# A change to a kernel

A Trainium2 kernel in raw Bass. Each change is traced through the code before it is run; then its result is given, and at the end why.

## The inputs

From the reference program:

~~~python
D_MODEL = 1024
BATCH = 1
SEQ = 256
DEPTH = 2
POOL_WINDOWS = (2, 4, 8, 16)
N_POOL_GROUPS = len(POOL_WINDOWS)
POOL_WIDTH = D_MODEL // 2
POOL_GROUP = POOL_WIDTH // N_POOL_GROUPS
RET_HEADS = 4
RET_QK_DIM = 64
RET_V_DIM = 128
RET_WIDTH = RET_HEADS * RET_V_DIM
RET_CHUNK = 128
ROPE_BASE = 10000.0
AB_SPLITS = (POOL_WIDTH,
             POOL_WIDTH + RET_HEADS * RET_QK_DIM,
             POOL_WIDTH + 2 * RET_HEADS * RET_QK_DIM,
             POOL_WIDTH + 2 * RET_HEADS * RET_QK_DIM + RET_WIDTH)
AB_IN = POOL_WIDTH + 2 * RET_HEADS * RET_QK_DIM + 2 * RET_WIDTH
AB_OUT_IN = POOL_WIDTH + RET_WIDTH
HGRN_HEADS = 8
HGRN_EXPAND = 128
HGRN_FDIM = HGRN_HEADS * HGRN_EXPAND
HGRN_V_DIM = D_MODEL // HGRN_HEADS
HGRN_CHUNK = 32
C_SPLITS = (HGRN_FDIM, 2 * HGRN_FDIM, 2 * HGRN_FDIM + D_MODEL)
C_IN = 2 * HGRN_FDIM + 2 * D_MODEL
PEER_HEADS = 8
PEER_NKEYS = 128
PEER_EXPERTS = PEER_NKEYS * PEER_NKEYS
PEER_KEY_DIM = 256
PEER_HALF = PEER_KEY_DIM // 2
def setup_inputs(seed=0):
    out = dict(first_inputs(seed))
    for name, value in second_inputs(seed + 1).items():
        if name != "x":
            out[name + "_2"] = value
    return out
def setup_inputs(seed=0):
    import zlib
    import numpy as np
    out = dict(_drawn_inputs(seed))
    spreads = {}
    factors = {'pool_scale': 3.306, 'ret_norm_g': 3.698, 'hgrn_norm_g': 4.118}
    for name, (base, spread) in spreads.items():
        noise = np.random.default_rng([zlib.crc32(name.encode()), seed]).standard_normal(out[name].shape)
        drawn = base * np.exp(spread * noise) if base else spread * noise
        out[name] = jnp.asarray(drawn.astype(out[name].dtype))
    for name, factor in factors.items():
        out[name] = (out[name] * factor).astype(out[name].dtype)
    return out
~~~

## The kernel

This version passes the check below. Parts that the changes do not touch are left out, as marked.

~~~python
from contextlib import ExitStack
import numpy as np
import concourse.bass as bass
from concourse import mybir
F32 = mybir.dt.float32
F32R = mybir.dt.float32r
BF16 = mybir.dt.bfloat16
FP16 = mybir.dt.float16
U32 = mybir.dt.uint32
ALU = mybir.AluOpType
ACT = mybir.ActivationFunctionType
AX = mybir.AxisListType.X
P = 128
D = 1024
DC = D // P
T = 256
NT = T // P
# ... lines 18 to 23 left out
KEYS = 128
# ... lines 25 to 43 left out
SG, SR, SP_ = 4, 6, 64
SH = SG * SR
SW = SH * SP_
DN_ALPHA = 4.0 ** 0.25
# ... lines 48 to 61 left out
class Slab:
    def __init__(self, base, turn=None):
        self.base, self.turn = base, turn
    def __add__(self, n):
        return Slab(self.base + n, self.turn)
    def __sub__(self, n):
        return Slab(self.base - n, self.turn)
    @property
    def slot(self):
        return self.base % SLOTS
    def index(self, less=0):
        n = self.base - less
        return n if self.turn is None else self.turn * SLOTS + n
    def half(self):
        return self.base // 2 if self.turn is None else self.turn // 2 * SLOTS + self.base // 2
    def round(self, times=1, more=0):
        n = (self.base // SLOTS) * times + more
        return n if self.turn is None else self.turn * times + n
class Steps:
    def __init__(self, eng, sem):
        self.eng, self.sem, self.n = eng, sem, 0
    def do(self, ins):
        ins.then_inc(self.sem, 1)
        self.n += 1
    def join(self):
        self.eng.wait_ge(self.sem, self.n)
class Kernel:
    def __init__(self, nc, ctx, dram, out, stages):
# ... lines 90 to 92 left out
        self.count = {}
        for name, n, kind in STREAM:
            if STAGE_OF[name] not in stages:
                continue
            self.count[name] = n
# ... lines 98 to 105 left out
        def ps(name, shape):
            return ctx.enter_context(nc.psum_tensor(name, shape, F32))
        self.sem_names = []
        def sem(name):
            self.sem_names.append(name)
            return ctx.enter_context(nc.semaphore(name))
# ... lines 112 to 117 left out
        self.big = sb("work", [P, KEYS * T])
# ... lines 119 to 121 left out
        self.oh1 = self.oh1_all[:, :, :, :]
        self.pairs = sb("pairs_of_i1_i2", [P, 2, T, 2], FP16)
        self.i1, self.i2 = self.pairs[:, 0, :, :], self.pairs[:, 1, :, :]
        self.oh2_all = sb("gated_onehot_i2", [P, 2, PARTS, GB, EARLY], FP16)
        self.oh2 = self.oh2_all[:, :, :, :, :]
        self.mask2 = sb("mask_i2", [P, GB, EARLY], FP16)
        self.gate_all = sb("pairs_of_gate", [P, 3 * T * 2], FP16)
        self.gate = self.gate_all[:, 0:PARTS * T * 2].rearrange("p (b n t two) -> p b n t two", b=BATCHES, n=PARTS, t=GB)
        self.rest = self.oh2.rearrange("p j n t i -> p (j n t i)")[:, 0:2 * T].bitcast(F32)
        self.neg_i1 = sb("neg_i1", [P, T])
        self.ident = sb("ident", [P, P])
        self.iota_b = sb("iota_fp16", [P, P], FP16)
# ... lines 134 to 140 stand in the diff
        self.used = sem("slab_used")
        self.evac = sem("column_evacuated")
        self.const = sem("ident_loaded")
        self.iota = sem("iota_loaded")
        self.xload = sem("x_loaded")
        self.param = [sem(f"norm_param{i}_loaded") for i in range(3)]
        self.dve_step = sem("dve_step")
        self.act_step = sem("act_step")
# ... lines 149 to 155 stand in the diff
        self.rms_in = sem("rms_input_ready")
        self.meta_ready = sem("meta_normed")
        self.var = sem("variance_ready")
        self.sq = sem("squares_ready")
        self.std = sem("std_ready")
        self.stored = sem("output_stored")
        self.keys = sem("keys_loaded")
        self.meta = sem("meta_loaded")
        self.s_full = sem("scores_full")
        self.s_evac = sem("scores_evacuated")
        self.m_ready = sem("gate_max_subtracted")
# ... lines 167 to 187 left out
    def cols(self, s):
# ... lines 189 to 195 left out
    def rows(self, s, more=0):
# ... lines 197 to 205 left out
    def gate_pass(self, layer, late):
        if late:
            return self.col, EARLY, self.gates_before(layer, 1)
        return self.acc, 0, self.gates_before(layer, 0)
class Waits:
    def __init__(self, eng):
        self.eng, self.seen = eng, {}
    def next(self, sem, n=1):
        self.skip(sem, n)
        self.eng.wait_ge(sem, self.seen[sem.name])
    def skip(self, sem, n):
        self.seen[sem.name] = self.seen.get(sem.name, 0) + n
    def count(self, sem):
        return self.seen.get(sem.name, 0)
G_AT = (0, 2 * D, 4 * D)
NORMED = 6 * D
JUNK = 9 * D
# ... lines 223 to 230 left out
def view(t, at, *shape, p=P):
    n = int(np.prod(shape))
    v = t[0:p, at:at + n]
    if len(shape) == 1:
        return v
    names = "abcd"[:len(shape)]
    sizes = dict(zip(names[1:], shape[1:], strict=True))
    return v.rearrange(f"p ({' '.join(names)}) -> p {' '.join(names)}", **sizes)
class Lay:
    def __init__(self, k, at, end=KEYS * T):
        self.k, self.at, self.end = k, at, end
    def __call__(self, *shape, p=P):
        v = view(self.k.big, self.at, *shape, p=p)
        self.at += int(np.prod(shape))
        assert self.at <= self.end, (self.at, self.end)
# ... lines 246 to 249 left out
def sync_program(k, sp):
    w = Waits(sp)
    def put(name, s, n):
        if s.turn is not None or s.base >= SLOTS:
            sp.wait_ge(k.lo[s.slot], s.round())
        src = k.d[name][:, n, :] if name[0] == "v" else k.d[name][n, :, :]
        sp.dma_start(k.ring[s.slot][:, :], src).then_inc(k.load[s.slot], 16)
    def stream(name, at=0, to=None):
        first = k.first[name]
        to = k.count[name] if to is None else to
# ... lines 260 to 267 left out
    def row(name, dst, i, sem):
        src = k.d[name][i:i + 1, :]
        sp.dma_start(dst, src.to_broadcast([P, src.shape[1]])).then_inc(sem, 16)
    def load(dst, name, i):
        sp.dma_start(dst, k.d[name]).then_inc(k.mload[i], 16)
    def params(stage, between=lambda: None):
        def one_row(src, dst, sem):
            row(*src[:1], dst, src[1], sem)
# ... lines 276 to 279 left out
        def norm(slot, gain, bias=None):
            one_row(gain, view(k.big, G_AT[slot], D), k.param[slot])
            if bias:
                one_row(bias, view(k.big, G_AT[slot] + D, D), k.param[slot])
        if stage == "ab":
            ab = MixAB(k)
            for dst, name in ((ab.cos, "cos"), (ab.sin, "sin"), (ab.count, "pool_count"), (ab.pool_w, "pool_w"),
                              (ab.pool_scale, "pool_scale"), (ab.decay, "ret_decay")):
                one(dst, name, 0)
            one_row(("ret_g", 0), ab.gain, k.mload[0])
# ... lines 290 to 292 left out
        elif stage == "c":
# ... lines 294 to 298 left out
            one(c.gain, "hgrn_g", 1)
# ... lines 300 to 313 left out
    def peer(n):
# ... lines 315 to 317 left out
        if n:
            sp.wait_ge(k.h_part, k.parts_before(f"peer{layer}"))
        keys = view(k.big, KEYT, HP, KEYS)
        for quad in range(4):
            cut = slice(quad * 4, quad * 4 + 4)
# ... lines 323 to 340 left out
    sp.dma_start(view(k.big, JUNK, P), k.d["iota"]).then_inc(k.iota, 16)
# ... lines 342 to 345 left out
    def slab_between():
        nonlocal opened, calls
        calls += 1
        if calls >= 3 and opened < k.count[head]:
# ... lines 350 to 359 left out
    for t in range(NT):
        src = view(k.big, NORMED + t * D, D) if k.stages[-1] in ("s", "peer2") else k.h[:, t, :]
        for half in range(2):
            cut = slice(half * 512, (half + 1) * 512)
            sp.wait_ge(k.h_part, 4 * len(k.stages) - 3 + 2 * t + half)
            sp.dma_start(k.out[t * P:(t + 1) * P, cut], src[:, cut]).then_inc(k.stored, 16)
# ... lines 366 to 370 left out
def gpsimd_program(k, pool):
# ... lines 372 to 378 left out
    def stage(name, count):
        run(name, 0, count // SLOTS)
        some(name, count - count % SLOTS, count)
# ... lines 382 to 386 left out
    for name in k.stages:
        if name[:4] == "peer":
            peer(int(name[4]))
        else:
            for part in PARTS_OF[name]:
# ... lines 392 to 394 left out
                if k.first[part]:
                    stage(part, k.count[part])
                else:
                    some(part, 1, k.count[part])
class Tensor:
# ... lines 400 to 408 left out
    def bank_free(self, s):
        k = self.k
        if s.base >= SLOTS and k.cols_before[s.base - SLOTS + 1]:
            self.pe.wait_ge(k.evac, k.cols(s - (SLOTS - 1)))
    def features(self, s, n=T, fresh=False, at=0, bank=None):
        k = self.k
        bank = k.col[s.slot] if bank is None else bank
# ... lines 416 to 423 left out
        ins.then_inc(k.used, 1)
    def wide(self, s, c, banks, at=0):
        k = self.k
        self.slab_ready(s)
        for t in range(NT):
            cut = slice(at + t * P, at + (t + 1) * P)
            for half in range(2):
                n = slice(half * 512, (half + 1) * 512)
                ins = self.split_matmuls(banks[t * 2 + half][:, :], (k.x_hi[:, c, cut], k.x_lo[:, c, cut]),
                                         (k.w_hi[s.slot][:, n], k.w_lo[s.slot][:, n]), c == 0, c == DC - 1)
        ins.then_inc(k.used, 1)
    def rows(self, s, y_hi, y_lo, start, stop):
        k = self.k
        self.slab_ready(s)
        for t in range(NT):
            for half in range(2):
                cut, n = slice(t * P, (t + 1) * P), slice(half * 512, (half + 1) * 512)
                ins = self.split_matmuls(k.acc[t * 2 + half][:, :], (y_hi[:, cut], y_lo[:, cut]),
                                         (k.w_hi[s.slot][:, n], k.w_lo[s.slot][:, n]), start, stop,
                                         skip_group_check=True)
        ins.then_inc(k.used, 1)
# ... lines 445 to 449 left out
    def transpose_x(self, src, meta, parts, busy):
# ... lines 451 to 457 left out
        for t in range(NT):
            self.keep_busy(busy[t])
            for half in range(2):
                if parts:
                    pe.wait_ge(k.h_part, parts - 4 + 2 * t + half + 1)
                for c in range(4):
                    ins = pe.transpose(k.acc[t * 2 + half][:, c * P:(c + 1) * P],
                                       src[t][:, (4 * half + c) * P:(4 * half + c + 1) * P], k.ident[:, :])
                ins.then_inc(k.xt, 1)
        self.keep_busy(busy[NT])
    def peer(self, layer):
        k, pe, w = self.k, self.pe, self.w
        first = k.first[f"wq{layer}"]
        q = view(k.big, QT, HP, T)
        keys = view(k.big, KEYT, HP, KEYS)
        def scores(quad):
            w.next(k.keys, 16)
            pe.wait_ge(k.evac, k.cols_before[first + 4 * quad + 4])
            for t in range(NT):
                if quad >= 2:
                    w.next(k.s_evac)
                for j in range(4):
                    hp = quad * 4 + j
                    ins = pe.matmul(k.acc[(2 * quad + t) % 4][:, j * KEYS:(j + 1) * KEYS], q[:, hp, t * P:(t + 1) * P],
# ... lines 482 to 499 left out
        for t in range(NT):
            pe.transpose(k.misc[:, t * P:(t + 1) * P], r.i1[t], k.ident[:, :])
            pe.transpose(k.acc[0][:, t * P:(t + 1) * P], r.gate[t], k.ident[:, :])
            ins = pe.transpose(k.acc[0][:, T + t * P:T + (t + 1) * P], r.i2[t], k.ident[:, :])
# ... lines 504 to 506 left out
        def gates(b, late, wait=True):
# ... lines 508 to 551 left out
        self.row_slab(Slab(values), start=True)
# ... lines 553 to 564 left out
    def row_tail(self, end):
        k, pe = self.k, self.pe
        last = end - 1
        self.row_slab(Slab(end - SLOTS))
        def part(n, t, half):
            slot = n % SLOTS
            cut, cols = slice(t * P, (t + 1) * P), slice(half * 512, (half + 1) * 512)
            return self.split_matmuls(k.acc[t * 2 + half][:, :], (k.c_hi[slot][:, cut], k.c_lo[slot][:, cut]),
                                      (k.w_hi[slot][:, cols], k.w_lo[slot][:, cols]), False, n == last,
                                      skip_group_check=True)
        for n in (last - 1, last):
# ... lines 576 to 579 left out
        ins.then_inc(k.tile_full, 1)
        for half in range(2):
            part(last - 1, 1, half).then_inc(*((k.used, 1) if half else (k.half_done, 1)))
            part(last, 1, half).then_inc(*((k.used, 1) if half else (k.tile_full, 1)))
    def row_stage(self, name, count, at=0, to=None):
        for n in range(at, count - SLOTS if to is None else to):
            self.row_slab(Slab(self.k.first[name] + n), n == 0)
        if to is None:
            self.row_tail(self.k.first[name] + count)
def tensor_program(k, pe):
# ... lines 590 to 592 left out
    for name in k.stages:
        if name == "s" or k.after_s(name):
            src = [view(k.big, NORMED + t * D, D) for t in range(NT)]
        else:
            src = [k.h[:, t, :] for t in range(NT)]
        meta = view(k.big, NORMED + 2 * D, D, p=META) if name == "s" else None
        e.transpose_x(src, meta, k.parts_before(name), BUSY[name])
# ... lines 600 to 605 left out
class Scalar:
# ... lines 607 to 609 left out
        self.own = Steps(act, k.act_step)
    def split_lead(self, s):
        k, act = self.k, self.act
        if s.turn is None and s.base >= k.total:
            return
        if s.turn is not None or s.base >= SLOTS:
            act.wait_ge(k.used, s.index(SLOTS - 1))
        act.wait_ge(k.load[s.slot], s.round(16, 16))
        act.activation(k.w_hi[s.slot][:, :], k.ring[s.slot][:, :], ACT.Copy).then_inc(k.hi[s.slot], 1)
    def column(self, s, dst, func=ACT.Copy, n=T, src=None):
        k, act = self.k, self.act
        act.wait_ge(k.used, s.index(-1))
        src = k.col[s.slot][:, 0:n] if src is None else src(k.col[s.slot])
        act.activation(dst, src, func).then_inc(k.evac, 1)
        self.split_lead(s + self.AHEAD)
    def leads(self, first, count):
        for n in range(count):
            self.split_lead(Slab(first + n + self.AHEAD))
    def wide(self, last, parts, sem):
        k, act = self.k, self.act
        act.wait_ge(k.used, last + 1)
        for bank, dst, func in parts:
# ... lines 632 to 635 left out
        self.act.activation(k.x_hi[:, :, 0:META], k.misc[:, 0:DC * META].rearrange("p (c t) -> p c t", c=DC),
                            ACT.Copy).then_inc(k.xhi, 1)
    def lead_x(self, tiles, at=0):
        k, act, w = self.k, self.act, self.w
        for t in tiles:
            for half in range(2):
                w.next(k.xt)
                act.activation(k.x_hi[:, 4 * half:4 * half + 4, at + t * P:at + (t + 1) * P],
                               k.acc[t * 2 + half][:, :].rearrange("p (c t) -> p c t", c=4), ACT.Copy)\
                   .then_inc(k.xhi, 1)
    def std(self, src, dst, bias=0.0):
# ... lines 647 to 665 stand in the diff
        for half in range(2):
            self.w.next(k.rms_in)
            self.square(k.h[:, t, half * 512:(half + 1) * 512], 2 * t + half)
        self.tile_std(t)
    def finish(self, name, end):
        k, act = self.k, self.act
        after = k.stages[k.stages.index(name) + 1:][:1]
        act.activation(k.small[:, 46:47], k.small[:, 47:48], ACT.Sqrt)
        if after == ("s",):
            self.w.next(k.meta, 16)
            self.square(MixS(k).meta, 2 * NT)
            self.tile_std(NT)
        self.split_lead(Slab(end))
        if name in RMS_AFTER:
            for t in range(NT):
                self.tile_squares(t)
            if after:
                self.lead_x([0])
                self.split_lead(Slab(end + 1))
# ... lines 685 to 707 stand in the diff
            self.lead_x(range(NT), at=META)
    def peer(self, layer):
        k, act, w = self.k, self.act, self.w
        first = k.first[f"wq{layer}"]
        q = view(k.big, QT, HP, T)
        scores = view(k.big, SCORES, NT, HP * KEYS)
        def evacuate(quad):
            for t in range(NT):
                w.next(k.s_full)
                act.activation(scores[:, t, quad * 512:(quad + 1) * 512], k.acc[(2 * quad + t) % 4][:, :], ACT.Copy)\
                   .then_inc(k.s_evac, 1)
# ... lines 719 to 723 left out
        act_of = view(k.big, 0, KEYS, T)
# ... lines 725 to 740 left out
        act.activation(k.neg_i1[:, :], k.misc[:, 0:T], ACT.Copy, scale=-1.0).then_inc(k.i1_ready, 1)
# ... lines 742 to 750 left out
        def coef_lead(s):
            act.wait_ge(k.used, s.index(SLOTS - 1))
# ... lines 753 to 758 left out
        def onehots(b):
            act.wait_ge(k.g_full, b.index() + (k.gates_before(layer, 1) - 1))
            for t in range(GB):
                at = bass.ds(b.index() * GB + t, 1)
                act.activation(k.oh1[:, 1, t, :], k.iota_b[:, :], ACT.Abs, bias=k.neg_i1[:, at])\
                   .then_inc(k.oh1_abs, 1)
            act.wait_ge(k.oh1_abs, b.half() * GB + (k.scalar_onehots(layer) + 1) * GB)
            act.activation(k.oh1[:, 1, :, :], k.oh1[:, 1, :, :], ACT.Relu, bias=1.0, scale=-1.0)\
               .then_inc(k.oh1_ready, 1)
        def late(n, i=None):
            s = Slab(values + n + self.AHEAD, i)
            self.split_lead(s)
# ... lines 771 to 786 left out
        self.split_lead(Slab(at))
        coef_lead(Slab(at))
        with act.Fori(0, (VREST - SLOTS) // SLOTS) as i:
            for p in range(1, SLOTS + 1):
                self.split_lead(Slab(at + p, i))
                coef_lead(Slab(at + p, i))
        for n in range(KEYS - (VREST - SLOTS) % SLOTS, KEYS):
            self.split_lead(Slab(values + n))
            coef_lead(Slab(values + n))
class Route:
    def __init__(self, k):
# ... lines 798 to 805 left out
        self.half = lay(HEADS, TOPK).bitcast(U32)
        self.half_b = lay(SELS).bitcast(BF16).rearrange("p (n two) -> p n two", two=2)
        self.sums = [lay(HEADS) for _ in range(NT)]
class Vector:
    def __init__(self, k, dve):
        self.k, self.dve, self.w = k, dve, Waits(dve)
        self.own = Steps(dve, k.dve_step)
# ... lines 813 to 815 left out
        self.dve.tensor_tensor(k.x_lo[:, :, 0:META], k.misc[:, 0:DC * META].rearrange("p (c t) -> p c t", c=DC),
                               k.x_hi[:, :, 0:META].bitcast(F32), ALU.subtract).then_inc(k.x_ready, 1)
    def rest_x(self, at=0, lead=None):
        k, dve, w = self.k, self.dve, self.w
        before = w.count(k.xhi)
        for half in range(2):
            for t in range(NT):
                dve.wait_ge(k.xhi, before + (3 if half == 0 and t else 2 * t + half + 1))
                cut = (slice(None), slice(4 * half, 4 * half + 4), slice(at + t * P, at + (t + 1) * P))
                dve.tensor_tensor(k.x_lo[cut], k.acc[t * 2 + half][:, :].rearrange("p (c t) -> p c t", c=4),
                                  k.x_hi[cut].bitcast(F32), ALU.subtract).then_inc(k.x_ready, 1)
# ... lines 827 to 845 stand in the diff
        self.own.do(dve.reciprocal(k.small[:, 12 + t:13 + t], k.small[:, 8 + t:9 + t]))
        self.own.join()
    def layer_norm(self, slot, last, rms_next):
# ... lines 849 to 893 stand in the diff
            self.rms_norm(0, 2)
            self.mean_square(1)
            self.rest_meta()
            self.rms_norm(1, 2)
        else:
            scale(1, 1)
            self.w.skip(k.h_part, 4)
    def finish_rms(self, name, last):
        slot = 0 if name == "s" else 1
        for t in range(NT):
# ... lines 904 to 910 stand in the diff
    def mean_square(self, t):
        k, dve, own = self.k, self.dve, self.own
        sums = k.small[:, 40 + 2 * t:41 + 2 * t]
        if t < NT:
            self.w.next(k.sq, 2)
            own.do(dve.tensor_tensor(sums, sums, k.small[:, 41 + 2 * t:42 + 2 * t], ALU.add))
            own.join()
        else:
            self.w.next(k.sq)
        dve.tensor_scalar(k.small[:, 4 + t:5 + t], sums, 1.0 / D, RMS_EPS, ALU.mult, ALU.add).then_inc(k.var, 1)
    def rms_norm(self, t, slot):
# ... lines 922 to 925 left out
        for half in range(2):
            cut = slice(half * 512, (half + 1) * 512)
            self.w.next(k.rms_in)
            dve.scalar_tensor_tensor(view(k.big, NORMED + t * D + half * 512, 512), k.h[:, t, cut],
                                     k.small[:, 12 + t:13 + t], view(k.big, G_AT[slot], D)[:, cut],
                                     ALU.mult, ALU.mult).then_inc(k.h_part, 1)
    def norm_meta(self):
# ... lines 933 to 936 left out
        self.dve.scalar_tensor_tensor(view(k.big, NORMED + NT * D, D, p=META), MixS(k).meta,
                                      k.small[0:META, 12 + NT:13 + NT], view(k.big, G_AT[2], D)[0:META, :],
                                      ALU.mult, ALU.mult).then_inc(k.meta_ready, 1)
    def coef_early(self, src, s):
        k, dve = self.k, self.dve
        dve.tensor_copy(k.c_hi[s.slot][:, :], src).then_inc(k.coef_h, 1)
        self.coef_rest(src, s)
    def coef(self, src, s):
        k, dve = self.k, self.dve
        dve.wait_ge(k.used, s.index(SLOTS - 1))
        dve.tensor_copy(k.c_hi[s.slot][:, :], src).then_inc(k.coef_h, 1)
        dve.wait_ge(k.coef_h, k.rows(s, 1))
        dve.tensor_tensor(k.c_lo[s.slot][:, :], src, k.c_hi[s.slot][:, :].bitcast(F32),
                          ALU.subtract).then_inc(k.coef[s.slot], 1)
    def coef_rest(self, src, s):
        k, dve = self.k, self.dve
        dve.wait_ge(k.coef_h, k.rows(s, 1))
        dve.tensor_tensor(k.c_lo[s.slot][:, :], src, k.c_hi[s.slot][:, :].bitcast(F32),
                          ALU.subtract).then_inc(k.coef[s.slot], 1)
    def top16(self, rows, top, index):
        dve, own = self.dve, self.own
# ... lines 958 to 972 left out
    def route(self, t):
        k, dve, own = self.k, self.dve, self.own
        r = Route(k)
        scores = view(k.big, SCORES, NT, HP, KEYS)
        cand = view(k.big, CAND, HEADS, TOPK * TOPK)
# ... lines 978 to 981 left out
        own.do(dve.tensor_tensor(cand.rearrange("p h (a b) -> p h a b", a=TOPK),
                                 halves[:, :, 0, :].unsqueeze(3).to_broadcast(shape),
                                 halves[:, :, 1, :].unsqueeze(2).to_broadcast(shape), ALU.add))
# ... lines 985 to 987 left out
        own.do(dve.tensor_copy(r.sums[t], best[:, :, 0]))
        own.join()
        dve.tensor_tensor(best, best, r.sums[t].unsqueeze(2).to_broadcast([P, HEADS, TOPK]), ALU.subtract)\
           .then_inc(k.m_ready, 1)
        pick = view(k.big, PICK, SELS * TOPK // 2).bitcast(BF16).rearrange("p (n a) -> p n a", a=TOPK)
        heads = pick.rearrange("p (h k) a -> p h k a", k=TOPK)
        pairs = [P, SELS, TOPK // 2, 2]
        for half, dst in enumerate((r.i1[t], r.i2[t])):
# ... lines 996 to 1009 left out
            own.do(dve.tensor_reduce(dst, pick, AX, ALU.add))
            own.join()
    def peer(self, layer):
        k, dve, w, own = self.k, self.dve, self.w, self.own
# ... lines 1014 to 1017 left out
        for t in range(NT):
            w.next(k.e_ready)
            gate = r.gate[t].rearrange("p (h k) -> p h k", h=HEADS)
            own.do(dve.tensor_reduce(r.sums[t], gate, AX, ALU.add))
            own.join()
            own.do(dve.reciprocal(r.sums[t], r.sums[t]))
            own.join()
            dve.tensor_tensor(gate, gate, r.sums[t].unsqueeze(2).to_broadcast([P, HEADS, TOPK]), ALU.mult)\
# ... lines 1026 to 1029 left out
        own.do(dve.tensor_copy(k.i2, k.acc[0][:, T:2 * T].unsqueeze(2).to_broadcast([P, T, 2])))
        left = k.rest.rearrange("p (b t) -> p b t", t=GB)
        own.do(dve.tensor_scalar(k.rest, k.acc[0][:, 0:T], GATE_UNIT, None, ALU.mult))
# ... lines 1033 to 1039 left out
        experts = view(k.big, 0, KEYS, T)
        def onehots(b, late, wait=True):
# ... lines 1042 to 1130 left out
def vector_program(k, dve):
    e = Vector(k, dve)
    e.own.do(dve.memset(k.small[:, :], 1.0))
    e.own.join()
    e.own.do(dve.memset(k.small[:, 49:50], LN_EPS))
    dve.wait_ge(k.iota, 16)
    e.own.do(dve.tensor_copy(k.iota_b[:, :], view(k.big, JUNK, P)))
    dve.wait_ge(k.xload, 16 * NT)
    for name in k.stages:
        e.rest_x(META if name == "s" else 0, lead=Slab(0) if name == k.stages[0] else None)
        if name[:4] == "peer":
            e.peer(int(name[4]))
            last = k.first[f"v{name[4]}"] + KEYS - 1
        else:
            MIXERS[name](k).vector(e)
            last = k.first[f"{name}_out"] + k.count[f"{name}_out"] - 1
        if name in RMS_AFTER:
            e.finish_rms(name, last)
        else:
# ... lines 1150 to 1152 left out
            e.layer_norm({"ab": 0, "c": 2}.get(name, 1), last, before_s)
def scalar_program(k, act):
    e = Scalar(k, act)
    act.wait_ge(k.dve_step, 1)
    for t in range(NT):
        e.lead_x([t])
        e.split_lead(Slab(t))
    e.split_lead(Slab(NT))
    for name in k.stages:
        if name[:4] == "peer":
            e.peer(int(name[4]))
            end = k.first[f"v{name[4]}"] + KEYS
        else:
            MIXERS[name](k).scalar(e)
            end = k.first[f"{name}_out"] + k.count[f"{name}_out"]
            e.leads(k.first[f"{name}_out"] + MIXERS[name].OUT_AHEAD,
                    k.count[f"{name}_out"] - MIXERS[name].OUT_AHEAD - SLOTS)
        e.finish(name, end)
class MixAB:
    HALF = 32
    PAD = 16
    CONSTS = 7
    OUT_AHEAD = 4
    def __init__(self, k):
# ... lines 1177 to 1181 left out
        self.count = lay(POOLG, T)
# ... lines 1183 to 1185 left out
        self.gain = lay(RH * P)
# ... lines 1187 to 1198 left out
        self.var, self.std, self.inv = lay(NT * RH), lay(NT * RH), lay(NT * RH)
        self.y = lay(8, T)
    def tensor(self, e):
# ... lines 1202 to 1214 left out
        for g in range(POOLG):
            ins = pe.matmul(k.acc[g // 2][:, g % 2 * T:(g % 2 + 1) * T], self.pool_w[:, g, :],
# ... lines 1217 to 1221 left out
        for h in range(RH):
            rows = slice(h * self.HALF, (h + 1) * self.HALF)
            for src, to, out in ((0, slice(0, T), slice(0, T)), (1, slice(P, T), slice(T, T + P))):
                for half in range(2):
                    r = self.rot[half]
                    ins = pe.matmul(k.acc[h][:, out], r[rows, 1, src * P:(src + 1) * P], r[rows, 0, to],
# ... lines 1228 to 1233 left out
        for h in range(RH):
            cut = slice(h * P, (h + 1) * P)
# ... lines 1236 to 1252 left out
    def scalar(self, e):
# ... lines 1254 to 1265 left out
        act.activation(k.small[:, 46:47], k.small[:, 47:48], ACT.Sqrt)
        e.std(self.var, self.std)
# ... lines 1268 to 1275 left out
    def vector(self, e):
        k, dve, w, own = self.k, e.dve, e.w, e.own
# ... lines 1278 to 1286 left out
        end = self.PAD + T
        for j in range(POOLG):
            for g in range(j, POOLG):
                at = self.PAD - (2 ** (g + 1) - 2 ** (j + 1))
                src = self.u if j == 0 else self.win[(j - 1) % 2]
                own.do(dve.tensor_tensor(self.win[j % 2][:, g, at:end], src[:, g, at:end],
                                         src[:, g, at - 2 ** j:end - 2 ** j], ALU.add))
            own.join()
            own.do(dve.tensor_tensor(self.pooled[:, j, :], self.win[j % 2][:, j, self.PAD:], self.count[:, j, :],
# ... lines 1296 to 1303 left out
        for n, (half, table) in enumerate(((0, self.cos), (1, self.sin), (1, self.cos), (0, self.sin))):
# ... lines 1305 to 1309 left out
        dve.tensor_tensor(self.rot[1], self.prod[2], self.prod[3], ALU.add).then_inc(m["rope_ready"], 1)
        split(4, 5, 6)
        w.next(m["pool_mixed"])
        for g in range(POOLG):
            ins = dve.tensor_scalar(self.y[:, g, :], k.acc[g // 2][:, g % 2 * T:(g % 2 + 1) * T],
# ... lines 1315 to 1318 left out
        for h in range(RH):
            w.next(m["ret_scores"])
            dve.tensor_tensor(self.probs[:, h, :], k.acc[h][:, 0:3 * P], self.decay[:, h, :], ALU.mult)\
# ... lines 1322 to 1326 left out
        own.do(dve.tensor_tensor(self.g, self.g, self.gain.unsqueeze(1).to_broadcast([P, NT, RH * P]), ALU.mult))
# ... lines 1328 to 1336 left out
        dve.tensor_scalar(self.var, self.mean_var[:, :, 1], LN_EPS, None, ALU.add).then_inc(k.var, 1)
        e.coef(self.y[:, SLOTS, :], Slab(out + SLOTS))
        w.next(k.std)
        own.do(dve.reciprocal(self.inv, self.std))
        own.join()
        for pair in range(2):
# ... lines 1343 to 1348 left out
            cut = slice(2 * pair * P, 2 * (pair + 1) * P)
# ... lines 1350 to 1354 left out
class MixC:
# ... lines 1356 to 1358 left out
    def __init__(self, k):
# ... lines 1360 to 1365 left out
        self.gain = lay(CH)
# ... lines 1367 to 1383 left out
        self.msq, self.var, self.std, self.inv = (lay(NT * CH) for _ in range(4))
# ... lines 1385 to 1390 left out
    def outer_banks(self, t):
        k, gate = self.k, self.k.first["c_gate"]
        spare = [k.col[(gate + n) % SLOTS] for n in (3, 4)]
        return [k.misc, spare[0], *([k.acc[2], k.acc[3]] if t == 0 else [spare[1]])]
# ... lines 1395 to 1399 left out
    def tensor(self, e):
# ... lines 1401 to 1405 left out
        for c in range(DC):
            e.wide(Slab(first + 16 + c), c, k.acc)
# ... lines 1408 to 1415 left out
        for t in range(NT):
            for h in range(CH):
                cut = slice(t * P, (t + 1) * P)
                ins = pe.matmul(self.block(k.acc, t, h), self.f[:, h, cut], self.q[:, h, cut],
# ... lines 1420 to 1425 left out
        for t in range(NT):
            for h in range(CH):
                ins = pe.transpose(self.block(k.acc, t, h), self.b[:, h, t * P:(t + 1) * P], k.ident[:, :])
# ... lines 1429 to 1431 left out
        def intra(t):
            for h in range(CH):
                pe.matmul(self.block(k.acc, t, h), self.probs[:, t, h, :], self.v[:, t, h * P:(h + 1) * P],
                          start=h % 4 == 0, stop=False, skip_group_check=True)
        def outers(group):
# ... lines 1437 to 1440 left out
            for h in range(half * 4, half * 4 + 4):
                for n, bank in zip(self.chunks(t), self.outer_banks(t), strict=True):
                    rows = slice(n % self.PER_TILE * CCH, (n % self.PER_TILE + 1) * CCH)
# ... lines 1444 to 1446 left out
        def cross(group):
            t, half = self.GROUPS[group]
            pe.wait_ge(m["c_state"], self.states_before(group) + len(self.chunks(t)))
            for h in range(half * 4, half * 4 + 4):
                for n in range(max(1, t * self.PER_TILE), (t + 1) * self.PER_TILE):
                    rows = slice(n % self.PER_TILE * CCH, (n % self.PER_TILE + 1) * CCH)
                    ins = pe.matmul(self.block(k.acc, t, h)[rows, :], self.q[:, h, n * CCH:(n + 1) * CCH],
# ... lines 1454 to 1480 left out
    def scalar(self, e):
# ... lines 1482 to 1488 left out
        halves = (slice(0, CH // 2), slice(CH // 2, CH))
# ... lines 1490 to 1494 left out
        def exp(dst, half, ready, scale=1.0):
            act.activation(dst[:, halves[half], :], self.b[:, halves[half], :], ACT.Exp, scale=scale)\
# ... lines 1497 to 1514 left out
        e.wide(first + 16 + DC - 1, [(k.acc[t * 2 + half], self.v[:, t, half * 512:(half + 1) * 512], ACT.Copy)
                                     for t in range(NT) for half in range(2)], m["c_wide"])
        def gates(*ns):
            for n in ns:
                e.column(Slab(first + 24 + n), self.g[:, n, :], ACT.Silu, src=lambda _: self.gate_bank(n)[:, 0:T])
# ... lines 1520 to 1525 left out
        def squares(t):
            w.next(m["c_out"])
            for h in range(CH):
                n = t * CH + h
                ins = act.activation(self.y[:, t, h * P:(h + 1) * P], self.block(k.acc, t, h), ACT.Square,
                                     accum_out=self.msq[:, n:n + 1])
            ins.then_inc(m["c_msq"], 1)
        def std(t):
            cut = slice(t * CH, (t + 1) * CH)
            e.std(self.var[:, cut], self.std[:, cut])
# ... lines 1536 to 1541 left out
    def vector(self, e):
        k, dve, w, own = self.k, e.dve, e.w, e.own
        m = k.m
        before = k.cols_before[k.first["c_in"]]
# ... lines 1546 to 1573 left out
        last = self.b_last.rearrange("p h n -> p (h n)")
# ... lines 1575 to 1585 left out
        for b in range(4):
            w.next(m["c_scores"])
            t, h = divmod(4 * b, CH)
            dve.copy_predicated(self.probs[:, t, h:h + 4, :], self.causal.unsqueeze(1).to_broadcast([P, 4, P]),
                                k.acc[b][:, :].rearrange("p (h c) -> p h c", h=4)).then_inc(m["c_probs"], 1)
        def finish(t):
            cut = slice(t * CH, (t + 1) * CH)
            w.next(m["c_msq"])
            dve.tensor_scalar(self.var[:, cut], self.msq[:, cut], 1.0 / P, LN_EPS, ALU.mult, ALU.add)\
               .then_inc(k.var, 1)
# ... lines 1596 to 1605 left out
        for group, (t, half) in enumerate(self.GROUPS):
# ... lines 1607 to 1631 left out
class MixS:
    XS = SW // P
    CONVS = XS + 2 * SG
    TAPS, SC_TAPS = 4, 3
# ... lines 1636 to 1663 left out
        self.after = lay(P)
        self.dt_bias, self.a_log, self.d_skip = lay(SH), lay(SH), lay(SH)
        self.gain = lay(self.XS)
# ... lines 1667 to 1675 left out
        self.sums = lay(3, NT + 1, SH)
        self.t = [lay(NT + 1, SH) for _ in range(5)]
        self.msq, self.var, self.std, self.inv = (lay(NT * SG) for _ in range(4))
# ... lines 1679 to 1703 left out
    def tensor(self, e):
# ... lines 1705 to 1707 left out
        before = k.cols_before[first]
# ... lines 1709 to 1721 left out
        def gate_slab(s, j):
# ... lines 1723 to 1736 left out
            ins.then_inc(k.used, 1)
# ... lines 1738 to 1858 left out
    def scalar(self, e):
# ... lines 1860 to 1862 left out
        before = k.cols_before[first]
        last = self.TAPS - 1
# ... lines 1865 to 1872 left out
        def last_tap(n):
            act.wait_ge(k.used, first + n + 1)
            if n > SLOTS:
                act.wait_ge(m["s_silu"], n - SLOTS)
            act.activation(self.conv[n % SLOTS], k.col[(first + n) % SLOTS][:, 0:TM], ACT.Copy,
                           scale=self.conv_w[:, n - 1, last:last + 1]).then_inc(m["s_tap"], 1)
        def gate(q):
            for t, bank in enumerate(self.gate_banks(first)):
                if t == 0:
                    w.next(m["s_z"])
                else:
                    act.wait_ge(k.used, first + self.INS + 4 * q + 4)
                act.activation(self.z[:, t, q * 512:(q + 1) * 512], bank[:, :], ACT.Copy).then_inc(m["s_zc"], 1)
        def squares(t):
            w.next(m["s_gated"])
            for g in range(SG):
                ins = act.activation(self.x[:, t, self.group(g)], self.y[:, t, self.group(g)], ACT.Square,
                                     accum_out=self.msq[:, t * SG + g:t * SG + g + 1])
            ins.then_inc(m["s_msq"], 1)
        w.next(k.mload[2], 16 * self.LOADS)
        for n in range(self.SLABS):
            if 2 <= n <= self.INS:
                silu(n - 1)
            if n == 3:
                w.next(m["s_dtb"])
                act.activation(self.a_log, self.a_log, ACT.Exp).then_inc(m["s_exps"], 1)
                act.activation(self.t[1], self.t[0], ACT.Exp, scale=-1.0).then_inc(m["s_exps"], 1)
# ... lines 1900 to 1902 left out
            if n == 8:
                w.next(m["s_diff"])
                act.activation(self.sums, self.sums, ACT.Exp).then_inc(m["s_exp2"], 1)
# ... lines 1906 to 1927 left out
        for g in range(SG):
            for t in range(NT):
                at = t * SG + g
                ins = act.activation(self.y[:, t, self.group(g)], self.y[:, t, self.group(g)], ACT.Copy,
                                     scale=self.inv[:, at:at + 1])
            ins.then_inc(m["s_y"], 1)
        def evacuate(b):
            w.next(m["s_yT"])
            for c in range(2):
                i = 2 * b + c
                ins = act.activation(self.yT[:, i, :], self.banks[b % 4][:, c * T:(c + 1) * T], ACT.Copy,
                                     scale=self.gain[:, i:i + 1])
# ... lines 1940 to 1949 left out
    def per_head(self, s, rows=P):
        return s.unsqueeze(2).to_broadcast([rows, s.shape[1], SP_])
    def vector(self, e):
        k, dve, w, own = self.k, e.dve, e.w, e.own
# ... lines 1954 to 1956 left out
        before = k.cols_before[first]
# ... lines 1958 to 1964 left out
        def conv(n):
            w.next(m["s_tap"])
            out, col, last = self.conv[n % SLOTS], k.col[(first + n) % SLOTS], self.TAPS - 1
# ... lines 1968 to 1996 left out
        def states(g):
# ... lines 1998 to 2004 left out
            dve.tensor_tensor(self.state[:, 1, cut], self.state[:, 1, cut], psum[1], ALU.add).then_inc(m["s_state"], 1)
# ... lines 2006 to 2043 left out
        def add_group(n):
# ... lines 2045 to 2050 left out
            dve.tensor_tensor(y, y, k.misc[:, 0:self.GW], ALU.add).then_inc(m["s_ysum"], 1)
        def short_copy(g):
            at = first + self.GATED + 3 * g
            dve.wait_ge(k.used, at + 1)
            dve.tensor_copy(self.sc_c, k.col[at % SLOTS][:, 0:self.SC_N]).then_inc(k.evac, 1)
        def short_conv(g):
            at = first + self.GATED + 3 * g + 1
            x, y = k.col[at % SLOTS][:, 0:self.SC_N], self.sc_y[:, g, :]
            dve.wait_ge(k.used, at + 1)
# ... lines 2060 to 2069 left out
        def short_gate(g):
            at = first + self.GATED + 3 * g + 2
            dve.wait_ge(k.used, at + 1)
# ... lines 2073 to 2083 left out
        for n in range(self.SLABS + 2):
# ... lines 2085 to 2094 left out
            if n == 4:
# ... lines 2096 to 2098 left out
                dve.tensor_scalar(self.t[2], z, 1.0, None, ALU.add).then_inc(m["s_w"], 1)
# ... lines 2100 to 2158 left out
            if n == self.SILU + 4:
                w.next(m["s_msq"], NT)
                dve.tensor_scalar(self.var, self.msq, 1.0 / self.GW, RMS_EPS, ALU.mult, ALU.add).then_inc(k.var, 1)
# ... lines 2162 to 2164 left out
            if n == 0:
                dve.wait_ge(k.used, first + 1)
# ... lines 2167 to 2169 left out
            if n == self.SLABS:
                w.next(k.std)
                dve.reciprocal(self.inv, self.std).then_inc(k.rms_in, 1)
# ... lines 2173 to 2201 left out
def arrange(inputs):
# ... lines 2203 to 2205 left out
    half = [np.concatenate([np.arange(at + h * 64 + lo, at + h * 64 + lo + 32) for h in range(RH)])
            for lo in (0, 32) for at in (512, 768)]
# ... lines 2208 to 2235 left out
    count = np.arange(1, T + 1)
# ... lines 2237 to 2281 left out
~~~

## The check

Each version is built for the chip and then run in the instruction-level simulator with its race detector on. The run must end, and the outputs must be finite and agree with the reference within bounds. A version can fail by a data race, a semaphore race, a deadlock, NaN or inf, wrong values, a read of memory that it has not written, or a refusal by the build. The simulator fills memory that was never written with NaN and refuses most reads of bytes that still belong to an earlier tile.

## Change 1, to the kernel above

~~~diff
--- before.py
+++ after.py
@@ -134,7 +134,8 @@
         self.small = sb("small", [P, 128])
         self.col = [ps(f"col{i}", [P, 512]) for i in range(SLOTS)]
         self.misc = ps("misc", [P, 512])
-        self.acc = [ps(f"acc{i}", [P, 512]) for i in range(4)]
+        self.acc_all = ps("acc", [P, 4 * 512])
+        self.acc = [self.acc_all[:, i * 512:(i + 1) * 512] for i in range(4)]
         self.load = [sem(f"slab_loaded{i}") for i in range(SLOTS)]
         self.hi = [sem(f"hi_ready{i}") for i in range(SLOTS)]
         self.lo = [sem(f"lo_ready{i}") for i in range(SLOTS)]
@@ -149,7 +150,7 @@
         self.h_part = sem("h_part_ready")
         self.tile_full = sem("tile_summed_in_psum")
         self.half_done = sem("half_of_slab_done")
-        self.mean = sem("mean_ready")
+        self.mean = sem("row_sum_ready")
         self.xt = sem("x_transposed")
         self.xhi = sem("x_hi_ready")
         self.x_ready = sem("x_ready")
@@ -647,19 +648,21 @@
         k, act = self.k, self.act
         self.w.next(k.var)
         act.activation(dst, src, ACT.Sqrt, bias=bias).then_inc(k.std, 1)
-    def centred_squares(self, t):
-        k = self.k
+    def centred_std(self, t):
+        k, act = self.k, self.act
         self.w.next(k.mean)
-        for half in range(2):
-            self.square(k.acc[t * 2 + half][:, :], 2 * t + half, bias=k.small[:, 20 + t:21 + t])
-    def tile_std(self, t, bias=0.0):
-        self.std(self.k.small[:, 4 + t:5 + t], self.k.small[:, 8 + t:9 + t], bias)
-    def square(self, src, n, bias=0.0):
+        self.square(k.h[:, t, :], 2 * t, bias=k.small[:, 16 + t:17 + t], scale=-float(D))
+        act.wait_ge(k.sq, self.w.count(k.sq))
+        act.activation(k.small[:, 8 + t:9 + t], k.small[:, 40 + 2 * t:41 + 2 * t], ACT.Sqrt, bias=k.small[:, 49:50],
+                       scale=1.0 / D ** 3).then_inc(k.std, 1)
+    def tile_std(self, t):
+        self.std(self.k.small[:, 4 + t:5 + t], self.k.small[:, 8 + t:9 + t])
+    def square(self, src, n, bias=0.0, scale=1.0):
         k, act, rows, cols = self.k, self.act, src.shape[0], src.shape[1]
         if self.w.count(k.sq):
             act.wait_ge(k.sq, self.w.count(k.sq))
-        act.activation(view(k.big, JUNK, cols, p=rows), src, ACT.Square, bias=bias, accum_out=k.small[0:rows, 40 + n:41 + n])\
-           .then_inc(k.sq, 1)
+        act.activation(view(k.big, JUNK, cols, p=rows), src, ACT.Square, bias=bias, scale=scale,
+                       accum_out=k.small[0:rows, 40 + n:41 + n]).then_inc(k.sq, 1)
         self.w.skip(k.sq, 1)
     def tile_squares(self, t):
         k = self.k
@@ -685,23 +688,15 @@
                 self.lead_x([1])
                 self.split_lead(Slab(end + 2))
             return
-        eps = k.small[:, 49:50]
+        self.centred_std(0)
+        self.split_lead(Slab(end + 1))
+        self.centred_std(1)
         if after != ("s",):
-            for t in range(NT):
-                self.centred_squares(t)
-            for t in range(NT):
-                self.tile_std(t, eps)
-            self.split_lead(Slab(end + 1))
             self.lead_x([0])
             self.lead_x([1])
             self.split_lead(Slab(end + 2))
         else:
-            for t in range(NT):
-                self.centred_squares(t)
-                if t:
-                    self.tile_std(0, eps)
-                self.split_lead(Slab(end + 1 + t))
-            self.tile_std(1, eps)
+            self.split_lead(Slab(end + 2))
             self.lead_meta()
             for t in range(NT):
                 self.tile_squares(t)
@@ -827,19 +822,14 @@
                 if lead is not None and half == t == 0:
                     split_rest(k, dve, lead)
         w.skip(k.xhi, 4)
-    def add_residual(self, t, half, last, alpha, sums=False, saved=False):
-        k, dve, own = self.k, self.dve, self.own
+    def add_residual(self, t, half, last):
+        k, dve = self.k, self.dve
         if half == 0:
             self.w.next(k.tile_full)
         elif t:
             dve.wait_ge(k.used, last + 1)
         acc, h = k.acc[t * 2 + half][:, :], k.h[:, t, half * 512:(half + 1) * 512]
-        ins = dve.scalar_tensor_tensor(h if saved else acc, h, alpha, acc, ALU.mult, ALU.add,
-                                       accum_out=k.small[:, 16 + 2 * t + half:17 + 2 * t + half] if sums else None)
-        if saved:
-            ins.then_inc(k.rms_in, 1)
-        else:
-            own.do(ins)
+        dve.scalar_tensor_tensor(h, h, 1.0, acc, ALU.mult, ALU.add).then_inc(k.rms_in, 1)
     def inverse_std(self, t):
         k, dve = self.k, self.dve
         self.w.next(k.std)
@@ -849,45 +839,34 @@
         k, dve, own = self.k, self.dve, self.own
         gain, bias = view(k.big, G_AT[slot], D), view(k.big, G_AT[slot] + D, D)
         means = self.w.count(k.mean)
-        def residual(t, half):
-            self.add_residual(t, half, last, DN_ALPHA, sums=True)
-        def minus_mean(t):
+        def residual(t):
+            self.w.next(k.tile_full)
+            if t:
+                dve.wait_ge(k.used, last + 1)
+            dve.scalar_tensor_tensor(k.h[:, t, :], k.h[:, t, :], DN_ALPHA, k.acc_all[:, t * D:(t + 1) * D],
+                                     ALU.mult, ALU.add, accum_out=k.small[:, 16 + t:17 + t]).then_inc(k.mean, 1)
+            self.w.skip(k.mean, 1)
+        def centre(t):
+            dve.wait_ge(k.mean, means + t + 1)
+            own.do(dve.tensor_scalar(k.small[:, 20 + t:21 + t], k.small[:, 16 + t:17 + t], -1.0 / D, None, ALU.mult))
             own.join()
-            dve.tensor_scalar(k.small[:, 20 + t:21 + t], k.small[:, 16 + 2 * t:17 + 2 * t],
-                              k.small[:, 17 + 2 * t:18 + 2 * t], -1.0 / D, ALU.add, ALU.mult).then_inc(k.mean, 1)
-            self.w.skip(k.mean, 1)
-        def centre(t, half):
-            self.w.next(k.sq)
-            dve.wait_ge(k.mean, means + t + 1)
-            acc = k.acc[t * 2 + half][:, :]
-            own.do(dve.scalar_tensor_tensor(acc, acc, k.small[:, 20 + t:21 + t], gain[:, half * 512:(half + 1) * 512],
-                                            ALU.add, ALU.mult))
-        def variance(t):
-            dve.tensor_scalar(k.small[:, 4 + t:5 + t], k.small[:, 40 + 2 * t:41 + 2 * t],
-                              k.small[:, 41 + 2 * t:42 + 2 * t], 1.0 / D, ALU.add, ALU.mult).then_inc(k.var, 1)
+            own.do(dve.scalar_tensor_tensor(view(k.big, NORMED + t * D, D), k.h[:, t, :], k.small[:, 20 + t:21 + t],
+                                            gain, ALU.add, ALU.mult))
         def scale(t, half):
-            cut, acc = slice(half * 512, (half + 1) * 512), k.acc[t * 2 + half][:, :]
-            dve.scalar_tensor_tensor(k.h[:, t, cut], acc, k.small[:, 12 + t:13 + t], bias[:, cut], ALU.mult, ALU.add)\
-               .then_inc(k.rms_in if rms_next else k.h_part, 1)
-        residual(0, 0)
-        residual(0, 1)
-        minus_mean(0)
-        residual(1, 0)
+            cut = slice(half * 512, (half + 1) * 512)
+            dve.scalar_tensor_tensor(k.h[:, t, cut], view(k.big, NORMED + t * D, D)[:, cut], k.small[:, 12 + t:13 + t],
+                                     bias[:, cut], ALU.mult, ALU.add).then_inc(k.rms_in if rms_next else k.h_part, 1)
+        residual(0)
         self.w.next(k.param[slot], 32)
-        centre(0, 0)
-        residual(1, 1)
-        minus_mean(1)
-        centre(0, 1)
-        variance(0)
-        centre(1, 0)
-        centre(1, 1)
-        variance(1)
-        own.join()
+        centre(0)
+        residual(1)
         self.inverse_std(0)
         scale(0, 0)
         scale(0, 1)
+        centre(1)
         self.inverse_std(1)
         scale(1, 0)
+        self.w.skip(k.sq, NT)
         if rms_next:
             self.mean_square(0)
             scale(1, 1)
@@ -904,7 +883,7 @@
             for half in range(2):
                 if t and half:
                     self.mean_square(0)
-                self.add_residual(t, half, last, 1.0, saved=True)
+                self.add_residual(t, half, last)
         self.rms_norm(0, slot)
         self.mean_square(1)
         self.rms_norm(1, slot)
~~~

### Trace

1. The diff by hunk.
 - Constructor: `acc_all` is one PSUM tensor [P, 2048] F32. `acc[i]` becomes its 512-column slice.
 - Semaphore `mean` is renamed.
 - Scalar: `centred_squares` becomes `centred_std`, which reads `h`, `small[16+t]`, `small[40+2t]` and `small[49]`, writes `small[8+t]`, and increments `sq` once and `std` once. `square` gains `scale`; its JUNK output is now 1024 columns wide.
 - `finish`: both branches run `centred_std(0)`, `split_lead(end+1)`, `centred_std(1)`.
 - Vector `add_residual`: only the saved form remains.
 - `layer_norm`: the residual goes to `h` over two banks at once, with its sum in `small[16+t]`. The centred product goes to NORMED+t*D in `big`, and `scale` reads it there.
 - `finish_rms`: new call signature.

2. PSUM space and banks. `acc_all` takes 2048*4 = 8192 bytes, the same as four tensors of 2048 bytes, and holds the place of the old `acc` in the allocation order. Slice i covers bytes 2048*i to 2048*(i+1) of it, one bank. Each printed matmul still targets one slice, so the one-bank rule for a matmul holds. `k.acc[h][:, out]` and `.rearrange` act on an access pattern as they did on a handle.

3. Is the two-bank Vector read legal? Tile 0 reads columns 0 to 1023 and tile 1 reads 1024 to 2047. PSUM is the only PSUM tensor input, and `h` is in SBUF. The Trainium skill's advanced page says one instruction may read several PSUM banks. The output is fp32 in SBUF and the accumulator is one column. Legal.

4. Does `residual(0)` meet a TensorE write? `row_tail` increments `tile_full` after the tile 0 parts; the loop header lines 576 to 579 are left out, but the old code read both tile 0 halves on this same single wait. Remaining parts write `acc[2]` and `acc[3]`, which are other banks. For t = 1, the second `tile_full` comes with `part(last, 1, 0)`, and `dve.wait_ge(k.used, last + 1)` is met by `part(last, 1, 1)`. The joined read is behind both waits, so neither bank is still being written.

5. Writing `h` early: who else reads it? The stage's own transposes read it at the start, and the row sums that raise `tile_full` come after those on the in-order TensorE. Scalar reads `h` only after `w.next(k.mean)`, raised by `residual(t)` on completion. Vector's `centre(t)` waits `means + t + 1`: with means = 0, 1 for t = 0 and 2 for t = 1. Increments come only from Vector, in order.

6. Removed `sq` waits. They once kept `centre` from overwriting `acc` while Scalar squared it. Now `centre` only reads `h`. The write to `h` is in `scale`, after `inverse_std(t)` waits `std`; that increment is on the Sqrt issued behind `act.wait_ge(k.sq, self.w.count(k.sq))`. So the square's read of `h[:, t, :]` is complete. Closed by that pair.

7. Arithmetic. Square of (-1024*h + sum) is D^2*(h-mean)^2. Summed over D elements it is D^3*var. Sqrt with scale 1/D^3 and bias LN_EPS gives sqrt(var+eps). Then `centre` gives (h - sum/D)*gain, and `scale` multiplies by 1/std and adds bias. The factor 1024 is a power of two, so it adds no mantissa error. The values match the old formula.

8. Same-engine read-after-write. On Scalar, `small[40+2t]` is an accumulator output used as Sqrt input; the `sq` wait stands between. `small[16+t]` crosses through `mean`. On Vector, `small[20+t]` is produced by `own.do` and followed by `own.join`; the NORMED write is also `own.do`, and `inverse_std` ends in `self.own.join()` before `scale` reads it. Order for tile 1: `centre(1)`, `inverse_std(1)`, `scale(1, 0)`. Covered.

9. Semaphore counts. Scalar adds 2 to `sq` per layer norm; Vector skips NT = 2. Before stage s, the meta square adds 1 first. With base 0: meta 1, centred 2 and 3, `tile_squares(0)` 4 and 5. Vector: meta next 1 (its call is in lines left out), skip to 3, `mean_square(0)` next 2 gives 5. Agrees. `std` increments keep the order meta, tile 0, tile 1. `var` loses two increments and Scalar loses the two matching `next` calls. `rms_in`: four from `scale`, four consumed by `rms_norm` and four by `tile_squares`.

10. Reuse of `small`. `tile_squares(0)` overwrites `small[40]` after `rms_in` from `scale(0, 0)`, itself behind `std`, so the Sqrt has read it. `small[12]` is rewritten by the rms path only after a `std` that depends on squares of both scaled halves. Ordered.

11. NORMED before stage s: `rms_norm(0)` overwrites what `scale(0, *)` reads. Its half 0 waits `rms_in` for `scale(0, 0)` and half 1 for `scale(0, 1)`, each half matching. Meta uses NORMED+2*D, apart from both tiles.

12. NORMED and wide JUNK against the ending stage. NORMED covers 6144 to 8191, JUNK 9216 to 10239. In a peer stage `act_of` covers all of `big`. `tile_full` needs the last coefficients, and those need every expert column to have been read. JUNK was already D columns wide for the meta square, though on META rows only.

13. NORMED against early DMA loads. The new scratch is used in every layer norm, and stage constants may be loaded early. The values of `KEYT` and the start of each `Lay` are left out. An overlap cannot be shown; before s the same NORMED region is already scratch.

14. Could `split_lead(end+1)`, now ahead of `centred_std(1)`, deadlock? It needs `used` ≥ end+1-(SLOTS-1). Eight banks less misc and four acc leave SLOTS = 3, so `used` ≥ end-1, raised by TensorE alone. Its load needs a `lo` of slab end-2, already past. Whether sync waits on `h_part` before that slab lies in lines 315 to 317, left out; the s branch already took this lead before its last std.

15. Do the idle-filling `keep_busy` matmuls strike `acc`? Their bank is left out. The new version leaves `acc` sooner than the old one, which used it until `scale`, so this exposure shrinks.

16. Weighing. Arithmetic, counts and every printed ordering close. The riskiest new access is the NORMED scratch in `big`: its write-read pair closes with `self.own.join()` in `inverse_std`, and its overlap with early loads rests on unseen offsets. The forecast is that the version passes, with a race over `big` as the main remaining doubt.

Verdict before the run: it passes the check (chance of passing: 75 in 100).

### Result

The version passed the check. It also gave the right result on a Trainium2 chip.

## Why change 1 passed

A near version failed with a data race:

~~~text
PsumBankConflict: PSUM bank conflict (core 0): DVE READ(acc) and the earlier Activation READ(acc) both use PSUM bank 4, partitions 0-31, and nothing orders them: the earlier instruction is Activation instruction #47 and engine DVE is only synchronized with Activation instructions through #44.
Prior Instruction I-1431 : ACT Activation wait:S[row_sum_ready]>=1 out=[dt.float32@work_set+9216:[[32768, 128], [1, 1024]], dt.float32@small_set+40:[[128, 128], [1, 1]]] in=[dt.float32@acc_set:[[2048, 128], [1, 1024]], dt.float32@small_set+16:[[128, 128], [1, 1]], -1024, 0] func=ActivationFunctionType.Square  update:S[squares_ready]++1
[cut]
~~~

From that version to this one:

~~~diff
--- before.py
+++ after.py
@@ -652,5 +652,5 @@
         k, act = self.k, self.act
         self.w.next(k.mean)
-        self.square(k.acc_all[:, t * D:(t + 1) * D], 2 * t, bias=k.small[:, 16 + t:17 + t], scale=-float(D))
+        self.square(k.h[:, t, :], 2 * t, bias=k.small[:, 16 + t:17 + t], scale=-float(D))
         act.wait_ge(k.sq, self.w.count(k.sq))
         act.activation(k.small[:, 8 + t:9 + t], k.small[:, 40 + 2 * t:41 + 2 * t], ACT.Sqrt, bias=k.small[:, 49:50],
@@ -844,7 +844,6 @@
             if t:
                 dve.wait_ge(k.used, last + 1)
-            acc = k.acc_all[:, t * D:(t + 1) * D]
-            dve.scalar_tensor_tensor(acc, k.h[:, t, :], DN_ALPHA, acc, ALU.mult, ALU.add,
-                                     accum_out=k.small[:, 16 + t:17 + t]).then_inc(k.mean, 1)
+            dve.scalar_tensor_tensor(k.h[:, t, :], k.h[:, t, :], DN_ALPHA, k.acc_all[:, t * D:(t + 1) * D],
+                                     ALU.mult, ALU.add, accum_out=k.small[:, 16 + t:17 + t]).then_inc(k.mean, 1)
             self.w.skip(k.mean, 1)
         def centre(t):
@@ -852,10 +851,10 @@
             own.do(dve.tensor_scalar(k.small[:, 20 + t:21 + t], k.small[:, 16 + t:17 + t], -1.0 / D, None, ALU.mult))
             own.join()
-            own.do(dve.scalar_tensor_tensor(k.h[:, t, :], k.acc_all[:, t * D:(t + 1) * D], k.small[:, 20 + t:21 + t],
+            own.do(dve.scalar_tensor_tensor(view(k.big, NORMED + t * D, D), k.h[:, t, :], k.small[:, 20 + t:21 + t],
                                             gain, ALU.add, ALU.mult))
         def scale(t, half):
             cut = slice(half * 512, (half + 1) * 512)
-            dve.scalar_tensor_tensor(k.h[:, t, cut], k.h[:, t, cut], k.small[:, 12 + t:13 + t], bias[:, cut],
-                                     ALU.mult, ALU.add).then_inc(k.rms_in if rms_next else k.h_part, 1)
+            dve.scalar_tensor_tensor(k.h[:, t, cut], view(k.big, NORMED + t * D, D)[:, cut], k.small[:, 12 + t:13 + t],
+                                     bias[:, cut], ALU.mult, ALU.add).then_inc(k.rms_in if rms_next else k.h_part, 1)
         residual(0)
         self.w.next(k.param[slot], 32)
~~~

The easiest place to break is tile 0 after `residual(0)` raises `mean`. That one increment releases Scalar's square, and Vector's `centre(0)` waits only for the same count, so the two can run together. `self.w.skip(k.sq, NT)` adds no wait.

In the near version both read `k.acc_all[:, t * D:(t + 1) * D]`. The message names the Square: it waits on `row_sum_ready` for 1, reads 1024 columns from the start of `acc` and writes `work` at 9216, so it is tile 0's. It does not identify the DVE instruction. That is likely `centre(0)`, since `residual(1)` reads the other two banks.

The deciding rule is in the message and in the Trainium skill's PSUM page: two engines on one bank and quadrant need an order even when both only read. The page reports wrong data and a hardware error for this pairing. The near version was not run on a chip as far as shown.

Here `residual` writes `k.h[:, t, :]`, Scalar has `self.square(k.h[:, t, :], 2 * t, ...)`, and `centre` reads `k.h[:, t, :]`. The concurrent reads are in SBUF, where no bank rule applies. `centre` writes NORMED, so `h` is overwritten only by `scale`, behind `inverse_std` and its `std` wait, which follows the square. `residual` alone reads `acc` here, behind `tile_full` and, for tile 1, `used`.

The trace in hindsight. The forecast was right. Step 6 decided it: after the removed `sq` waits, `centre` only reads `h`, and `scale` writes `h` behind `std`. That establishes the memory ordering. It never asks whether Scalar and Vector reads could share a PSUM bank, the fault of the near version, and step 16 names the NORMED scratch as the riskiest access instead. Step 14's SLOTS = 3 fits `acc` starting at bank 4. Steps 12 to 15, and part of 4 and 9, rested on left-out lines. The result leaves no failure from early loads over NORMED or from `keep_busy` in the checked run.

To carry over. When a change removes waits between ScalarE and VectorE around a PSUM accumulator, list every access by bank and quadrant, reads included, and check that only one engine touches the bank or that a wait orders them. Then check what orders the overwrite of the SBUF copy that replaces it.
